# A change to a kernel

A Trainium2 kernel in Tile. Each change is traced through the code before it is run; then its result is given, and at the end why.

## The inputs

From the reference program:

~~~python
D_MODEL = 1024
BATCH = 1
SEQ = 1024
DEPTH = 1
N_GROUPS = 4
GROUP_WIDTH = D_MODEL // N_GROUPS
D_MIX = N_GROUPS * GROUP_WIDTH
CONV_KERNEL = 31
MLA_HEADS = 4
MLA_NOPE = 64
MLA_ROPE = 32
MLA_V = GROUP_WIDTH // MLA_HEADS
MLA_Q_RANK = 192
MLA_KV_RANK = 128
ROPE_BASE = 10000.0
ATTN_BLOCK = 128
POOL_WINDOWS = (2, 4, 8, 16)
POOL_CH = GROUP_WIDTH // len(POOL_WINDOWS)
GMLP_HEADS = 4
GMLP_HEAD_DIM = GROUP_WIDTH // GMLP_HEADS
GMLP_CHUNK = 128
D_FF = 4 * D_MODEL
NORM_EPS = 1e-6
D_CONV_IN = 2 * GROUP_WIDTH
D_MLA_IN = MLA_Q_RANK + MLA_KV_RANK + MLA_ROPE
D_POOL_IN = GROUP_WIDTH
D_GMLP_IN = 2 * GROUP_WIDTH
D_IN = D_CONV_IN + D_MLA_IN + D_POOL_IN + D_GMLP_IN
kernel_name = "hybrid_parallel_head_group_trunk"
_drawn_inputs = setup_inputs
def setup_inputs(seed: int = 0) -> dict:
    key = jax.random.key(seed)
    ks = jax.random.split(key, 24)
    def normal(k, shape, scale):
        return jax.random.normal(k, shape, jnp.float32) * scale
    def gain(k, shape):
        return 1.0 + normal(k, shape, 0.05)
    positions = (jnp.arange(SEQ, dtype=jnp.int32)[None, :]
                 + jax.random.randint(ks[1], (BATCH, 1), 0, 1024, dtype=jnp.int32))
    return {
        'x': normal(ks[0], (BATCH, SEQ, D_MODEL), 1.0),
        'positions': positions,
        'mix_norm_g': gain(ks[2], (DEPTH, D_MODEL)),
        'w_in': normal(ks[3], (DEPTH, D_MODEL, D_IN), D_MODEL ** -0.5),
        'conv_dw_w': normal(ks[4], (DEPTH, CONV_KERNEL, GROUP_WIDTH), CONV_KERNEL ** -0.5),
        'conv_dw_b': normal(ks[5], (DEPTH, GROUP_WIDTH), 0.02),
        'conv_ln_g': gain(ks[6], (DEPTH, GROUP_WIDTH)),
        'conv_ln_b': normal(ks[7], (DEPTH, GROUP_WIDTH), 0.02),
        'conv_pw_w': normal(ks[8], (DEPTH, GROUP_WIDTH, GROUP_WIDTH), GROUP_WIDTH ** -0.5),
        'mla_q_norm_g': gain(ks[9], (DEPTH, MLA_Q_RANK)),
        'mla_w_uq': normal(ks[10], (DEPTH, MLA_Q_RANK, MLA_HEADS * (MLA_NOPE + MLA_ROPE)), MLA_Q_RANK ** -0.5),
        'mla_kv_norm_g': gain(ks[11], (DEPTH, MLA_KV_RANK)),
        'mla_w_ukv': normal(ks[12], (DEPTH, MLA_KV_RANK, MLA_HEADS * (MLA_NOPE + MLA_V)), MLA_KV_RANK ** -0.5),
        'pool_w': normal(ks[13], (DEPTH, len(POOL_WINDOWS), POOL_CH, POOL_CH), POOL_CH ** -0.5),
        'pool_scale': gain(ks[14], (DEPTH, GROUP_WIDTH)),
        'gmlp_norm_g': gain(ks[15], (DEPTH, GROUP_WIDTH)),
        'gmlp_ws': normal(ks[16], (DEPTH, GMLP_HEADS, GMLP_CHUNK, GMLP_CHUNK), GMLP_CHUNK ** -0.5),
        'gmlp_bs': 1.0 + normal(ks[17], (DEPTH, GMLP_HEADS, GMLP_CHUNK), 0.1),
        'group_norm_g': gain(ks[18], (DEPTH, N_GROUPS, GROUP_WIDTH)),
        'w_out': normal(ks[19], (DEPTH, D_MIX, D_MODEL), D_MIX ** -0.5),
        'ffn_norm_g': gain(ks[20], (DEPTH, D_MODEL)),
        'w_ff1': normal(ks[21], (DEPTH, D_MODEL, D_FF), D_MODEL ** -0.5),
        'w_ff2': normal(ks[22], (DEPTH, D_FF, D_MODEL), D_FF ** -0.5),
        'final_norm_g': gain(ks[23], (D_MODEL,)),
    }
def setup_inputs(seed=0):
    import zlib
    import numpy as np
    out = dict(_drawn_inputs(seed))
    spreads = {}
    factors = {'conv_dw_b': 3.403,
     'conv_ln_b': 7.512,
     'mla_q_norm_g': 2.918,
     'pool_scale': 3.129,
     'gmlp_norm_g': 5.846}
    for name, (base, spread) in spreads.items():
        noise = np.random.default_rng([zlib.crc32(name.encode()), seed]).standard_normal(out[name].shape)
        drawn = base * np.exp(spread * noise) if base else spread * noise
        out[name] = __import__('jax').numpy.asarray(drawn.astype(out[name].dtype))
    for name, factor in factors.items():
        out[name] = (out[name] * factor).astype(out[name].dtype)
    return out
~~~

## The kernel

This version passes the check below. Parts that the changes do not touch are left out, as marked.

~~~python
import math
import numpy as np
import concourse.bass as bass
from concourse import mybir
F32 = mybir.dt.float32
F32R = mybir.dt.float32r
BF16 = mybir.dt.bfloat16
I32 = mybir.dt.int32
AF = mybir.ActivationFunctionType
ALU = mybir.AluOpType
AX = mybir.AxisListType
P = 128
NW = 5
NRAW = 2
NB = 8
NM = 2
NPT = (7, 13)
NWARM = 16
T = 1024
NT = T // P
D = 1024
KD = D // P
FF = 4096
NFT = FF // P
GW = 256
CK = 31
NH = 4
EPS = 1e-6
NEG = -(2.0 ** 100)
QK_SCALE = 96 ** -0.5
WINDOWS = (2, 4, 8, 16)
TWO_PI = 2.0 * math.pi
# ... lines 33 to 35 left out
MAGIC = 1.5 * 2.0 ** 23
C_PS = 0
C_LNG = 2
C_LNB = 4
C_DWB = 6
C_QG0 = 8
C_G1 = 9
C_KVG = 10
C_GG = 11
C_BS = 19
C_INVF = 23
C_PHASE = 24
C_PHN = 25
C_SIGN = 26
C_INVW = 27
C_RC = 29
C_DWW = 61
C_MIXG = C_DWW + 2 * CK
C_FFNG = C_MIXG + KD
NCOL = C_FFNG + KD
def trunk_kernel(tc, a):
# ... lines 57 to 61 left out
    with (
        tc.tile_pool(name="sb", bufs=1) as sb,
        tc.tile_pool(name="ps", bufs=1, space=bass.MemoryType.PSUM) as ps,
        tc.tile_pool(name="hbm", bufs=1, space=bass.MemoryType.DRAM) as hbm,
    ):
        _trunk(tc, nc, act, dve, pool, pe, sb, ps, hbm, a)
def _trunk(tc, nc, act, dve, pool, pe, sb, ps, hbm, a):
    LO, HI = slice(0, 64), slice(64, 128)
    PASSES = ((0, 0), (0, 1), (1, 0))
    def const(shape, name, dt=F32):
        return sb.tile(shape, dt, tag=name, name=name)
    BUFS = {"A": 4, "H": 4, "B": NB, "O": 4, "P": 4, "K": 4, "V": 4, "Z": 4}
    def U(tag, name, shape, dt=F32):
        return sb.tile([P] + shape, dt, tag=tag, name=name, bufs=BUFS[tag])
    def pair(tag, name, shape):
        return [U(tag, name + "_h", shape, F32R), U(tag, name + "_l", shape, F32R)]
    class HL:
        def __init__(self, name):
            self.part = [wslot(name + x) for x in "hl"]
        def __getitem__(self, key):
            p, x, c = key
            return self.part[x][p, c]
    def wslot(name):
        return sb.tile([P, 1024], F32R, tag="w", name=name, bufs=2 * NW)
    def M(name, shape):
        return sb.tile([P] + shape, F32, tag="M", name=name, bufs=NM)
    def N(name):
        return sb.tile([P, 512], F32, tag="N", name=name, bufs=1)
    def small(n, name, bufs=2):
        return sb.tile([P, n], F32, tag=name, name=name, bufs=bufs)
    def X(name):
        return ps.tile([P, 1024], F32, tag="X", name=name, bufs=2)
    def W(name):
        return ps.tile([P, 512], F32, tag="W", name=name, bufs=2)
    def K(name):
        return ps.tile([P, 512], F32, tag="K", name=name, bufs=1)
    def O(name):
        return ps.tile([P, 512], F32, tag="O", name=name, bufs=1)
    def split(h, l, src):
        act.activation(h, src, AF.Copy)
        dve.tensor_sub(l, src, h.bitcast(F32))
    def split_scaled(h, l, src, col):
        act.activation(h, src, AF.Copy, scale=col)
        dve.scalar_tensor_tensor(l, src, col, h.bitcast(F32), ALU.mult, ALU.subtract)
    def load_raw(src, n, name):
        raw = sb.tile([P, 1024], F32, tag="raw", name=name, bufs=NRAW)
        nc.sync.dma_start(raw[:, :n], src)
        return raw
    def split_w(raw, n, name, col=None, sub=None):
        w = HL(name)
        if sub is not None and sub is not dve:
# ... lines 113 to 120 left out
        return w
    def load_w(src, n, name, col=None, sub=None):
        return split_w(load_raw(src, n, name + "_raw"), n, name, col, sub)
    def mm3(out, lhs, rhs, start, stop, more=False):
        for i, (x, y) in enumerate(PASSES):
            pe.matmul(out, lhs(x), rhs(y), start=start and i == 0, stop=stop and i == 2, skip_group_check=more)
    def power(out, ssq, n, name, scale, expo):
        ms = small(n, name + "_ms")
        pool.tensor_scalar(ms, ssq, scale, EPS, ALU.mult, ALU.add)
        pool.tensor_tensor(out, ms, expo[:, :n], ALU.pow)
    def rstd(ssq, n, name, scale=1.0):
        rs = small(n, name + "_rs")
        power(rs, ssq, n, name, scale, nhalf)
        return rs
# ... lines 135 to 161 left out
    def load_xT(hf, kk):
        xraw[hf, kk] = U("O", "xraw", [1024])
        nc.sync.dma_start(xraw[hf, kk], a["xT"][hf, kk])
    def split_xT(hf, kk):
        raw = xraw[hf, kk]
        xT[hf][kk] = pair("B", "xT%d%d" % (hf, kk), [2, 512])
        for j in range(2):
            split_scaled(xT[hf][kk][0][:, j, :], xT[hf][kk][1][:, j, :], raw[:, j * 512:(j + 1) * 512],
                         cols[:, C_MIXG + 2 * kk + j:C_MIXG + 2 * kk + j + 1])
    def xk(hf, k, y, lo=0, hi=512):
        return xT[hf][k // 2][y][:, k % 2, lo:hi]
    xin = []
    def load_x(t):
        xin.append(U("V", "xin", [D]))
        nc.sync.dma_start(xin[t], a["x"][t])
# ... lines 177 to 186 left out
    def zmm(b, w, hf, ks=range(KD)):
        for k in ks:
            mm3(b, lambda x: w[:, x, k * P:(k + 1) * P], lambda y: xk(hf, k, y), k == 0, k == KD - 1)
    ycv = [None, None]
    acc = [None, None]
    def conv_gate(i, hf, ba, bg):
        sl = slice(hf * 512, (hf + 1) * 512)
        th = M("th", [512])
        dve.tensor_mul(th, bg, rb[:, sl])
        dve.scalar_tensor_tensor(ycv[i][:, sl], ba, 0.5, rb[:, sl], ALU.mult, ALU.mult)
        act.activation(th, th, AF.Tanh, scale=0.5)
        dve.scalar_tensor_tensor(ycv[i][:, sl], th, 1.0, ycv[i][:, sl], ALU.add, ALU.mult)
    wraw, wcm = [], []
    for i in range(2):
        wraw.append(sb.tile([P, 1024], F32, tag="raw", name="wcm%d_raw" % i, bufs=NRAW))
# ... lines 202 to 255 left out
    def tap0(i, hf):
        if hf == 0:
            acc[i] = U("K", "acc%d" % i, [T])
        sl = slice(hf * 512, (hf + 1) * 512)
        act.activation(acc[i][:, sl], ycv[i][:, sl], AF.Identity,
                       scale=cols[:, C_DWW + i * CK + CK - 1:C_DWW + i * CK + CK], bias=cols[:, C_DWB + i:C_DWB + i + 1])
    def lag(i, k, hf):
        lo, hi = max(k, hf * 512), (hf + 1) * 512
        return cols[:, C_DWW + i * CK + CK - 1 - k:C_DWW + i * CK + CK - k], ycv[i][:, lo - k:hi - k], acc[i][:, lo:hi]
    def pool_taps(hf, n):
        for k in range(1, n + 1):
            c, ya, aa = lag(1, k, hf)
            tap = U("Z", "tap", [512])[:, :ya.shape[1]]
            act.activation(tap, ya, AF.Copy, scale=c)
            pool.tensor_tensor(aa, aa, tap, ALU.add)
    def conv_taps(hf, n):
        todo = [(0, k) for k in range(1, CK)]
        for j, k in enumerate(range(n + 1, CK)):
            todo.insert(2 * j + n + 1, (1, k))
        for i, k in todo:
            c, ya, aa = lag(i, k, hf)
            dve.scalar_tensor_tensor(aa, ya, c, aa, ALU.mult, ALU.add)
# ... lines 278 to 282 left out
    for i in range(2):
# ... lines 284 to 288 left out
        dve.tensor_mul(zp[i], b, rb)
    def addsh(dst, src, sh, rows):
        pool.tensor_tensor(dst[rows, sh:], src[rows, sh:], src[rows, :T - sh], ALU.add)
        pool.tensor_scalar(dst[rows, :sh], src[rows, :sh], 1.0, 0.0, ALU.mult, ALU.add)
    def window_out(win, i):
        rc = small(16, "rc16", 2)
        dve.tensor_mul(rc, win[:, 0:16], cols[:, C_RC + 16 * i:C_RC + 16 * (i + 1)])
        dve.tensor_sub(rc, rc, zp[i][:, 0:16])
        dve.scalar_tensor_tensor(zp[i], win, cols[:, C_INVW + i:C_INVW + i + 1], zp[i], ALU.mult, ALU.subtract)
        dve.tensor_copy(zp[i][:, 0:16], rc)
    ALL = slice(0, P)
# ... lines 300 to 311 left out
    CS = const([P, T], "CS")
# ... lines 313 to 323 left out
    act.activation(CS, ang, AF.Sin, scale=cols[:, C_SIGN:C_SIGN + 1])
    wz = {}
    def z_load(name, s):
        src, width = {"zgm": (a["w_gm"], 512), "zml": (a["w_ml"], 352)}[name]
        wz[name, s] = load_w(src[s], 2 * width, name + str(s))
# ... lines 329 to 349 left out
        rs = rstd(ssq, 1, "gr", 1.0 / GW)
# ... lines 351 to 365 left out
        rs = rstd(ssq, 2, "mr")
# ... lines 367 to 370 left out
    h = [None] * NT
    def load_wo(grp, ct, sub):
        wo[grp, ct] = load_w(a["w_out"][grp * 2 + ct], 1024, "wo%d_%d" % (grp, ct),
                             cols[:, C_GG + grp * 2 + ct:C_GG + grp * 2 + ct + 1], sub)
    def load_h(t):
        h[t] = U("AH"[t // 4], "h%d" % t, [D])
        nc.sync.dma_start(h[t], a["x"][t])
    def col_rstd(b, ss, n, name):
# ... lines 379 to 383 left out
        rs = small(4, name + "_cr")
        pool.tensor_tensor(rs[:, :n], ms[:, :n], nhalf[:, :n], ALU.pow)
        return rs
    def wo_acc(oT, rs, grp, t, name):
        b = X(name)
        for n in range(2):
# ... lines 390 to 393 left out
    def wo_tile(grp, hf, j):
        oT, rs = outs[grp, hf]
        wo_acc(lambda ct, x, lo: oT[x][:, ct, lo:lo + P], rs[:, j:j + 1], grp, 4 * hf + j, "wo")
    def gmlp_chain(hf, wst):
# ... lines 398 to 422 left out
        return oT, rstd(ssq, 4, "ogr", 1.0 / GW)
    def cm_tail(banks, scale_col, oT, name):
        ss = U("VP"[scale_col is None], "ss", [2, 512])
        for ct in range(2):
# ... lines 427 to 437 left out
        banks = []
# ... lines 439 to 459 left out
        rs = rstd(mv.rearrange("p (j c) -> p j c", c=2)[:, :, 1], 2, "lnr")
# ... lines 461 to 481 left out
        banks = []
# ... lines 483 to 507 left out
    def load_ws():
        wsr = load_raw(a["ws"], 640, "wsr")
        ws3 = wsr[:, 0:512].rearrange("p (h i) -> p h i", h=4)
        dve.tensor_mul(ws3, ws3, wsr[:, 512:640].unsqueeze(1).broadcast_to([P, 4, P]))
        return small_w(wsr, 512, "P", "wst")
    def small_w(raw, n, tag, name):
        w = U(tag, name, [2, n], F32R)
        split(w[:, 0], w[:, 1], raw[:, :n])
        return w
# ... lines 517 to 530 left out
    def rope_rows(hd):
        return (HI, LO)[hd % 2]
# ... lines 533 to 539 left out
    def kb_new(hf, hd):
        kb[hf][hd] = U("BK"[hf == 0], "kb%d%d" % (hf, hd), [2, 512], F32R)
        if hd > 1:
            r = rope_rows(hd)
            pool.tensor_scalar(kb[hf][hd][r], kb[hf][hd - 2][r].bitcast(F32), 1.0, 0.0, ALU.mult, ALU.add)
        return kb[hf][hd]
# ... lines 546 to 568 left out
        for c0 in range(0, n, 512):
# ... lines 570 to 600 left out
    def attend(hd, qp, pts):
# ... lines 602 to 604 left out
        for kp in range(nk // 2):
            b = W("ptb")
            diag = kp == nk // 2 - 1
            PT = U("Z", "PT", [2, 512], F32R)
# ... lines 609 to 636 left out
    def att_rstd(qp):
        rsA[qp] = col_rstd(K("ssA"), ssA[0][:, qp * 256:(qp + 1) * 256], 2, "cr")
    def att_tile(t):
        qp, o = t // 2, oA[t // 4]
        wo_acc(lambda ct, x, lo: o[ct][:, x, lo:lo + P], rsA[qp][:, t % 2:t % 2 + 1], 1, t, "woa")
    def h_norm(t):
        jk = M("hjunk", [512]).bitcast(BF16)
        act.activation(jk, h[t], AF.Square, accum_out=ssh[:, t:t + 1])
        power(rs2[:, t:t + 1], ssh[:, t:t + 1], 1, "gr", 1.0 / D, nhalf)
        act.activation(h[t], h[t], AF.Copy, scale=rs2[:, t:t + 1])
    def att_h(t):
        att_tile(t)
        h_norm(t)
    KH = KD // 2
    NPAIR = NFT // 2
    NEARLY = 10
    NCH = 4
    def unit(tag, name):
        return U(tag, name, [2, 512], F32R)
    def low(t):
        return t[:, 1].bitcast(F32)
    def high(t):
        return t[:, 0].bitcast(F32)
    def split_to(t, src):
        split(t[:, 0], t[:, 1], src)
        return t
    hb = {}
    raw_b = {}
    def transposed(hf, ks):
# ... lines 666 to 671 left out
    def hn_T0(kk):
        ks = (2 * kk, 2 * kk + 1)
        for k, (src, col) in zip(ks, transposed(0, ks)):
            t = hb["B11" if k < KH else "B21", k % KH] = unit("BBBK"[kk], "hnT")
            split_scaled(t[:, 0], t[:, 1], src, col)
    def hn_T1(j):
        (b12, g12), (b22, g22) = transposed(1, (j, j + KH))
        r = U("Z", "hb_raw", [1024])
        t1, r22 = r[:, 0:512], r[:, 512:]
        raw_b[j] = U("P", "hb_raw2", [2, 512])
        t2, t3 = raw_b[j][:, 0], raw_b[j][:, 1]
        act.activation(r22, b22, AF.Copy, scale=g22)
        b11 = hb["B11", j]
        dve.scalar_tensor_tensor(t1, b12, g12, high(b11), ALU.mult, ALU.subtract)
        dve.scalar_tensor_tensor(t3, b12, g12, r22, ALU.mult, ALU.subtract)
        dve.tensor_sub(t1, t1, low(b11))
        dve.tensor_sub(t2, r22, t1)
        hb["T1", j] = split_to(unit("BO"[j // 2], "hnT1"), t1)
        hb["B22", j] = split_to(unit("VVKO"[j], "hnB22") if j < 2 else unit("KO"[j // 3], "hnB22"), r22)
    def combine_2(j):
        t2, t3, b21 = raw_b[j][:, 0], raw_b[j][:, 1], hb["B21", j]
        r = sb.tile([P, 512], F32, tag="raw", name="hb_raw4", bufs=NRAW)
        dve.tensor_sub(r, high(b21), t2)
        dve.tensor_add(r, r, low(b21))
        hb["T2", j] = split_to(unit("Z", "hnT2"), t2)
        hb["T3", j] = split_to(unit("VVKO"[j], "hnT3"), t3)
        raw_b[j] = r
    def combine_3(j):
        hb["T4", j] = split_to(unit("P", "hnT4"), raw_b[j])
    def mm_half(b, w, name, start):
        for j in range(KH):
            mm3(b, lambda x: w[:, x, j * P:(j + 1) * P], lambda y: hb[name, j][:, y, :],
                start and j == 0, j == KH - 1, not start)
    def slot(name):
        return wslot(name).rearrange("p (x c) -> p x c", x=2)
    def E(name):
        return sb.tile([P, 512], F32, tag="e", name=name, bufs=1)
    def dram(name, n, dt=F32):
        return hbm.tile([P, n], dt, tag=name, name=name, bufs=1)
    fr = [[dram("fr%d_%d" % (p, i), 1024) for i in range(2)] for p in range(NPAIR)]
    fs = [{q: dram("fs%d_%d" % (p, q), 1024) for q in (0, 1, 3)} for p in range(NPAIR)]
    m1 = [dram("m1_%d" % p, 512) for p in range(NEARLY)]
    def f_out(p, q, b, s, f, stage):
        dve.tensor_add(f, b, s)
        dve.scalar_tensor_tensor(f, f, 0.0, f, ALU.max, ALU.mult)
        pool.dma_start(fr[p][q // 2][:, (q % 2) * 512:(q % 2 + 1) * 512], f)
        if q != 2:
            t = split_to(stage("fst"), f)
            pool.dma_start(fs[p][q], t.rearrange("p x c -> p (x c)").bitcast(F32))
    def load_w1(p, i, tag=None):
        raw = U(tag, "w1_raw", [1024]) if tag else sb.tile([P, 1024], F32, tag="raw", name="w1_raw", bufs=NRAW)
        nc.sync.dma_start(raw, a["w_ff1"][2 * p + i])
        return raw
    hs = [dram("hs%d" % t, D) for t in range(NT // 2)]
    def h_away():
        for t in range(4):
            nc.sync.dma_start(hs[t], h[4 + t])
    def h_back():
        for t in range(4):
            h[4 + t] = U("H", "h_back", [D])
            nc.sync.dma_start(h[4 + t], hs[t])
    def early(p):
        ra = load_w1(p, 0)
        w11 = split_to(slot("w1e"), ra[:, 0:512])
        w12 = split_to(slot("w1e"), ra[:, 512:])
        b = W("ffe")
        mm_half(b, w11, "B11", True)
        s1 = M("s1e", [512])
        act.activation(s1, b, AF.Copy)
        pool.dma_start(m1[p], s1)
        b = W("ffe")
        mm_half(b, w12, "B21", True)
        f_out(p, 0, b, s1, (E, N)[p % 2]("fe"), lambda n: sb.tile([P, 2, 512], F32R, tag="CS", name=n, bufs=1))
    def ff1_pair(p):
        ra, rb_ = load_w1(p, 0, "H"), load_w1(p, 1)
        a11, a12, a21, a22 = ra[:, 0:512], ra[:, 512:], rb_[:, 0:512], rb_[:, 512:]
        b = X("ffxy")
        bx, by = b[:, 0:512], b[:, 512:]
        s1 = E("s1")
        if p < NEARLY:
            nc.sync.dma_start(s1, m1[p])
            if p < 2:
                pe.matmul(bx, hb["B11", 0][:, 0, 0:P], hb["B11", 0][:, 0, :], start=True, stop=True)
            act.activation(bx, s1, AF.Copy)
        else:
            w11 = split_to(slot("w1s"), a11)
        dve.tensor_add(a21, a21, a22)
        dve.tensor_sub(a11, a21, a11)
        ws1 = split_to(slot("w1s"), a21)
        if p >= NEARLY:
            mm_half(bx, w11, "B11", True)
            act.activation(s1, bx, AF.Copy)
        mm_half(by, ws1, "T1", True)
        s5 = N("s5")
        act.activation(s5, by, AF.Copy)
        ws2 = split_to(slot("w1s"), a11)
        if p >= NEARLY:
            w12 = split_to(slot("w1s"), a12)
        dve.tensor_sub(a12, a12, a11)
        mm_half(bx, ws2, "T2", False)
        s2 = M("s2", [512])
        act.activation(s2, bx, AF.Copy)
        if p >= NEARLY:
            bz = W("ffz")
            mm_half(bz, w12, "B21", True)
            f_out(p, 0, bz, s1, s1, slot)
        w22 = split_to(slot("w1s"), a22)
        dve.tensor_sub(a22, a11, a22)
        bv = (K, O)[p % 2]("ffv")
        mm_half(bv, w22, "T4", True)
        s4 = M("s4", [512])
        act.activation(s4, bv, AF.Copy)
        ws3 = split_to(slot("w1s"), a22)
        mm_half(bx, ws3, "T3", False)
        f_out(p, 1, bx, s4, s4, slot)
        f_out(p, 3, bx, s5, s5, slot)
        ws4 = split_to(slot("w1s"), a12)
        mm_half(by, ws4, "B22", False)
        f_out(p, 2, by, s2, s2, slot)
    def f_split(src):
        return [split_to(unit("B", "fop"), x) for x in src]
    def w_split(src):
        return [split_to(slot("w2op"), x) for x in src]
    def f_load(pp, q):
        t = [unit("B", "fop") for p in pp]
        for x, p in zip(t, pp):
            nc.sync.dma_start(x.rearrange("p x c -> p (x c)").bitcast(F32), fs[p][q])
        return t
    def add_h(t, n, b, lo=0, hi=512):
        hs = h[t][:, n * 512 + lo:n * 512 + hi]
        dve.scalar_tensor_tensor(hs, b, rs2[:, t:t + 1], hs, ALU.mult, ALU.add)
    def product(b, fop, wop, start, then, js=range(4)):
        for j in js:
            for i in range(NCH):
                mm3(b[j], lambda x: fop[i][:, x, j * P:(j + 1) * P], lambda y: wop[i][:, y, :],
                    start and i == 0, i == NCH - 1, not start)
            then(j)
    def ff2_chunk(c, last):
        pp = range(NCH * c, NCH * (c + 1))
        fu, wu = [], []
        for p in pp:
            wu.append([U("ZP"[i], "w2_raw", [2, 512]) for i in range(2)])
            nc.sync.dma_start(wu[-1][0].rearrange("p x c -> p (x c)"), a["w_ff2"][2 * p])
        a11 = f_load(pp, 0)
        for i, p in enumerate(pp):
            nc.sync.dma_start(wu[i][1].rearrange("p x c -> p (x c)"), a["w_ff2"][2 * p + 1])
        a12 = f_load(pp, 1)
        for p in pp:
            fu.append([U("KO"[i], "f_raw", [2, 512]) for i in range(2)])
            for i in (1, 0):
                nc.sync.dma_start(fu[-1][i].rearrange("p x c -> p (x c)"), fr[p][i])
        b11, b12 = [w[0][:, 0] for w in wu], [w[0][:, 1] for w in wu]
        b21, b22 = [w[1][:, 0] for w in wu], [w[1][:, 1] for w in wu]
        f11, f12 = [f[0][:, 0] for f in fu], [f[0][:, 1] for f in fu]
        f21, f22 = [f[1][:, 0] for f in fu], [f[1][:, 1] for f in fu]
        xa = [X("ffa") for i in range(2)]
        A = [xa[j // 2][:, (j % 2) * 512:(j % 2 + 1) * 512] for j in range(4)]
        B = [W("ffb0"), W("ffb1"), K("ffb2"), O("ffb3")]
        wop = w_split(b11)
        product(A, a11, wop, True, lambda j: add_h(j, 0, A[j]))
        wop = w_split(b21)
        product(B, a12, wop, True, lambda j: add_h(j, 0, B[j]))
        t2 = []
        for i in range(NCH):
            dve.tensor_sub(f11[i], f11[i], f21[i])
            dve.tensor_add(f21[i], f21[i], f22[i])
            dve.tensor_sub(f22[i], f22[i], f11[i])
            dve.tensor_sub(b11[i], b12[i], b11[i])
            t2.append(U("V", "t2", [512]))
            dve.tensor_sub(t2[i], b22[i], b11[i])
        fop, wop = f_split(f22), w_split(t2)
        product(A, fop, wop, False, lambda j: add_h(j, 1, A[j]))
        for i in range(NCH):
            dve.tensor_sub(f12[i], f12[i], f22[i])
            dve.tensor_sub(b12[i], b22[i], b12[i])
            dve.tensor_sub(b21[i], b21[i], t2[i])
        fop, wop = f_split(f21), w_split(b11)
        product(B, fop, wop, True, lambda j: add_h(4 + j, 1, B[j]))
        fop, wop = f_split(f12), w_split(b22)
        def first(j):
            add_h(j, 1, B[j])
            if last:
                final(j)
        product(B, fop, wop, False, first)
        fop, wop = f_split(f11), w_split(b12)
        product(A, fop, wop, False, lambda j: add_h(4 + j, 1, A[j]))
        fop, wop = f_load(pp, 3), w_split(b21)
        def second(j):
            add_h(4 + j, 0, A[j])
            if last:
                final(4 + j)
        product(A, fop, wop, False, second, range(4 - last))
        if last:
            final_tile(fop, wop, A[3])
    def final_tile(fop, wop, b):
        t = NT - 1
        jk, ssq, ms = M("fjunk2", [512]).bitcast(BF16), small(4, "lnr_ms"), small(4, "ogs")
        pieces = [(512, 1024), (0, 256), (256, 512)]
        for n, (lo, hi) in enumerate(pieces):
            if n:
                for i in range(NCH):
                    mm3(b[:, lo:hi], lambda x: fop[i][:, x, 3 * P:], lambda y: wop[i][:, y, lo:hi],
                        False, i == NCH - 1, True)
                add_h(t, 0, b[:, lo:hi], lo, hi)
            act.activation(jk[:, lo:hi], h[t][:, lo:hi], AF.Square, accum_out=ssq[:, n:n + 1])
            pool.tensor_scalar(ms[:, n:n + 1], ssq[:, n:n + 1], 1.0 / D, epsr[:, t:t + 1] if n == 0 else ms[:, n - 1:n],
                               ALU.mult, ALU.add)
        rs = small(1, "mr_rs")
        pool.tensor_tensor(rs, ms[:, 2:3], nhalf[:, 0:1], ALU.pow)
        for lo, hi in pieces:
            dve.scalar_tensor_tensor(h[t][:, lo:hi], h[t][:, lo:hi], rs, fgain[:, lo:hi], ALU.mult, ALU.mult)
            nc.sync.dma_start(a["out"][t][:, lo:hi], h[t][:, lo:hi])
    def final(t):
        jk = M("fjunk", [512]).bitcast(BF16)
        ssq = small(1, "mssq")
        act.activation(jk, h[t], AF.Square, accum_out=ssq)
        ms, rs = small(1, "mr_ms"), small(1, "mr_rs")
        pool.tensor_scalar(ms, ssq, 1.0 / D, epsr[:, t:t + 1], ALU.mult, ALU.add)
        pool.tensor_tensor(rs, ms, nhalf[:, 0:1], ALU.pow)
        dve.scalar_tensor_tensor(h[t], h[t], rs, fgain, ALU.mult, ALU.mult)
        nc.sync.dma_start(a["out"][t], h[t])
    wst = load_ws()
    pw = small_w(load_raw(a["pool_w"], 256, "pw_raw"), 256, "P", "pw")
    def gmlp(hf):
        outs[3, hf] = gmlp_chain(hf, wst)
# ... lines 897 to 1104 left out
    todo = [lambda j=j: hn_T1(j) for j in range(KH)]
    for j in range(KH):
        todo.append(lambda j=j: combine_2(j))
        todo.append(lambda j=j: combine_3(j))
    for p in range(NEARLY):
        early(p)
        if p >= 1:
            for g in todo[:2 if p > 4 else 1]:
                todo.pop(0)()
    for g in todo:
        g()
    h_away()
    for p in range(NPAIR):
        ff1_pair(p)
    for c in range(NPAIR // NCH):
        if c == NPAIR // NCH - 1:
            fgain = sb.tile([P, D], F32, tag="raw", name="gain_fin", bufs=NRAW)
            nc.sync.dma_start(fgain, a["fin_g"].partition_broadcast(P))
        if c == 0:
            h_back()
        ff2_chunk(c, c == NPAIR // NCH - 1)
def _layout(i):
    f = {k: np.asarray(v) for k, v in i.items()}
    c = np.ascontiguousarray
    w_in = f["w_in"][0]
    def slab(w):
        k, n = w.shape
        return w.reshape(k // P, P, n).transpose(1, 0, 2)
    def cmt(lo):
        return slab(w_in[:, lo:lo + P]).reshape(P, KD * P)
    o = {}
    o["x"] = f["x"][0].reshape(NT, P, D)
# ... lines 1137 to 1165 left out
        lo = (g % 2) * 64
# ... lines 1167 to 1172 left out
    cols = np.zeros((P, NCOL), np.float32)
    def put(c0, v):
        v = np.asarray(v, np.float32).reshape(-1, P).T
        cols[:, c0:c0 + v.shape[1]] = v
# ... lines 1177 to 1189 left out
    cols[:, C_INVF] = np.tile(inv, 8)
    cols[:, C_SIGN] = 1.0
    for lo in (0, 64):
# ... lines 1193 to 1205 left out
def kernel(**inputs):
# ... lines 1207 to 1213 left out
    for name, v in arrays.items():
        feeds["in_" + name] = v
        aps[name] = nc.dram_tensor("in_" + name, v.shape, mybir.dt.from_np(v.dtype), kind="ExternalInput").ap()
    aps["out"] = nc.dram_tensor("out_0", (NT, P, D), F32, kind="ExternalOutput").ap()
# ... lines 1218 to 1222 left out
~~~

## The check

Each version is built for the chip and then run in the instruction-level simulator with its race detector on. The run must end, and the outputs must be finite and agree with the reference within bounds. A version can fail by a data race, a semaphore race, a deadlock, NaN or inf, wrong values, a read of memory that it has not written, or a refusal by the build. The simulator fills memory that was never written with NaN and refuses most reads of bytes that still belong to an earlier tile. Tile gives a tile its slot at its first write; tiles of one tag take their slots in the order in which the code first writes them, while other ready work may be reordered; a deadlock over slots is found when the kernel is built.

## Change 1, to the kernel above

~~~diff
--- before.py
+++ after.py
@@ -649,7 +649,8 @@
         h_norm(t)
     KH = KD // 2
     NPAIR = NFT // 2
-    NEARLY = 10
+    NEARLY = 12
+    AHEAD = 4
     NCH = 4
     def unit(tag, name):
         return U(tag, name, [2, 512], F32R)
@@ -686,15 +687,15 @@
         dve.scalar_tensor_tensor(t3, b12, g12, r22, ALU.mult, ALU.subtract)
         dve.tensor_sub(t1, t1, low(b11))
         dve.tensor_sub(t2, r22, t1)
-        hb["T1", j] = split_to(unit("BO"[j // 2], "hnT1"), t1)
-        hb["B22", j] = split_to(unit("VVKO"[j], "hnB22") if j < 2 else unit("KO"[j // 3], "hnB22"), r22)
+        hb["T1", j] = split_to(unit("V", "hnT1"), t1)
+        hb["B22", j] = split_to(unit("O", "hnB22"), r22)
     def combine_2(j):
         t2, t3, b21 = raw_b[j][:, 0], raw_b[j][:, 1], hb["B21", j]
-        r = sb.tile([P, 512], F32, tag="raw", name="hb_raw4", bufs=NRAW)
+        r = M("hb_raw4", [512])
         dve.tensor_sub(r, high(b21), t2)
         dve.tensor_add(r, r, low(b21))
         hb["T2", j] = split_to(unit("Z", "hnT2"), t2)
-        hb["T3", j] = split_to(unit("VVKO"[j], "hnT3"), t3)
+        hb["T3", j] = split_to(unit("BK"[j // 2], "hnT3"), t3)
         raw_b[j] = r
     def combine_3(j):
         hb["T4", j] = split_to(unit("P", "hnT4"), raw_b[j])
@@ -711,166 +712,272 @@
     fr = [[dram("fr%d_%d" % (p, i), 1024) for i in range(2)] for p in range(NPAIR)]
     fs = [{q: dram("fs%d_%d" % (p, q), 1024) for q in (0, 1, 3)} for p in range(NPAIR)]
     m1 = [dram("m1_%d" % p, 512) for p in range(NEARLY)]
-    def f_out(p, q, b, s, f, stage):
-        dve.tensor_add(f, b, s)
-        dve.scalar_tensor_tensor(f, f, 0.0, f, ALU.max, ALU.mult)
-        pool.dma_start(fr[p][q // 2][:, (q % 2) * 512:(q % 2 + 1) * 512], f)
-        if q != 2:
-            t = split_to(stage("fst"), f)
-            pool.dma_start(fs[p][q], t.rearrange("p x c -> p (x c)").bitcast(F32))
-    def load_w1(p, i, tag=None):
-        raw = U(tag, "w1_raw", [1024]) if tag else sb.tile([P, 1024], F32, tag="raw", name="w1_raw", bufs=NRAW)
-        nc.sync.dma_start(raw, a["w_ff1"][2 * p + i])
-        return raw
+    class Step:
+        def __init__(self, mm, ops=(), sums=(), loads=(), pre=None, post=None, split=None):
+            self.mm, self.ops, self.sums, self.loads = mm, ops, sums, loads
+            self.pre, self.post, self.split = pre, post, split
+            self.now = []
+    class Op:
+        def __init__(self, alloc, src):
+            self.alloc, self.src = alloc, src
+        def hi(self):
+            self.t = self.alloc()
+            act.activation(self.t[:, 0], self.src(), AF.Copy)
+        def lo(self):
+            dve.tensor_sub(self.t[:, 1], self.src(), high(self.t))
+    def run(steps):
+        def prep(k):
+            if k < len(steps):
+                for o in steps[k].ops:
+                    o.hi()
+                for o in steps[k].ops:
+                    o.lo()
+                for f in steps[k].sums:
+                    f()
+        def loads(k):
+            if k < len(steps):
+                for f in steps[k].loads:
+                    f()
+        with tc.manual_schedule():
+            for k in range(2 * AHEAD):
+                loads(k)
+            for k in range(AHEAD):
+                prep(k)
+            for k in range(len(steps) + 1):
+                loads(k + 2 * AHEAD)
+                if k and steps[k - 1].post:
+                    steps[k - 1].post()
+                prep(k + AHEAD)
+                for f in steps[k].now if k < len(steps) else ():
+                    f()
+                if k and steps[k - 1].split:
+                    steps[k - 1].split()
+                if k < len(steps):
+                    if steps[k].pre:
+                        steps[k].pre()
+                    steps[k].mm()
+    def w_slot():
+        return slot("wop")
     hs = [dram("hs%d" % t, D) for t in range(NT // 2)]
     def h_away():
         for t in range(4):
             nc.sync.dma_start(hs[t], h[4 + t])
     def h_back():
         for t in range(4):
-            h[4 + t] = U("H", "h_back", [D])
+            h[4 + t] = U("Z", "h_back", [D])
             nc.sync.dma_start(h[4 + t], hs[t])
-    def early(p):
-        ra = load_w1(p, 0)
-        w11 = split_to(slot("w1e"), ra[:, 0:512])
-        w12 = split_to(slot("w1e"), ra[:, 512:])
-        b = W("ffe")
-        mm_half(b, w11, "B11", True)
-        s1 = M("s1e", [512])
-        act.activation(s1, b, AF.Copy)
-        pool.dma_start(m1[p], s1)
-        b = W("ffe")
-        mm_half(b, w12, "B21", True)
-        f_out(p, 0, b, s1, (E, N)[p % 2]("fe"), lambda n: sb.tile([P, 2, 512], F32R, tag="CS", name=n, bufs=1))
-    def ff1_pair(p):
-        ra, rb_ = load_w1(p, 0, "H"), load_w1(p, 1)
-        a11, a12, a21, a22 = ra[:, 0:512], ra[:, 512:], rb_[:, 0:512], rb_[:, 512:]
-        b = X("ffxy")
-        bx, by = b[:, 0:512], b[:, 512:]
-        s1 = E("s1")
-        if p < NEARLY:
-            nc.sync.dma_start(s1, m1[p])
-            if p < 2:
-                pe.matmul(bx, hb["B11", 0][:, 0, 0:P], hb["B11", 0][:, 0, :], start=True, stop=True)
-            act.activation(bx, s1, AF.Copy)
-        else:
-            w11 = split_to(slot("w1s"), a11)
-        dve.tensor_add(a21, a21, a22)
-        dve.tensor_sub(a11, a21, a11)
-        ws1 = split_to(slot("w1s"), a21)
-        if p >= NEARLY:
-            mm_half(bx, w11, "B11", True)
-            act.activation(s1, bx, AF.Copy)
-        mm_half(by, ws1, "T1", True)
-        s5 = N("s5")
-        act.activation(s5, by, AF.Copy)
-        ws2 = split_to(slot("w1s"), a11)
-        if p >= NEARLY:
-            w12 = split_to(slot("w1s"), a12)
-        dve.tensor_sub(a12, a12, a11)
-        mm_half(bx, ws2, "T2", False)
-        s2 = M("s2", [512])
-        act.activation(s2, bx, AF.Copy)
-        if p >= NEARLY:
-            bz = W("ffz")
-            mm_half(bz, w12, "B21", True)
-            f_out(p, 0, bz, s1, s1, slot)
-        w22 = split_to(slot("w1s"), a22)
-        dve.tensor_sub(a22, a11, a22)
-        bv = (K, O)[p % 2]("ffv")
-        mm_half(bv, w22, "T4", True)
-        s4 = M("s4", [512])
-        act.activation(s4, bv, AF.Copy)
-        ws3 = split_to(slot("w1s"), a22)
-        mm_half(bx, ws3, "T3", False)
-        f_out(p, 1, bx, s4, s4, slot)
-        f_out(p, 3, bx, s5, s5, slot)
-        ws4 = split_to(slot("w1s"), a12)
-        mm_half(by, ws4, "B22", False)
-        f_out(p, 2, by, s2, s2, slot)
-    def f_split(src):
-        return [split_to(unit("B", "fop"), x) for x in src]
-    def w_split(src):
-        return [split_to(slot("w2op"), x) for x in src]
-    def f_load(pp, q):
-        t = [unit("B", "fop") for p in pp]
-        for x, p in zip(t, pp):
-            nc.sync.dma_start(x.rearrange("p x c -> p (x c)").bitcast(F32), fs[p][q])
-        return t
+    def f_whole(p, q, b, s, f):
+        dve.tensor_add(f, b, s)
+        dve.scalar_tensor_tensor(f, f, 0.0, f, ALU.max, ALU.mult)
+        pool.dma_start(fr[p][q // 2][:, (q % 2) * 512:(q % 2 + 1) * 512], f)
+    def f_parts(p, q, f, t):
+        split_to(t, f)
+        pool.dma_start(fs[p][q], t.rearrange("p x c -> p (x c)").bitcast(F32))
+    class Pair:
+        def __init__(self, p):
+            self.p = p
+        def load(self, i, tag=None):
+            t = U(tag, "w1_raw", [1024]) if tag else sb.tile([P, 1024], F32, tag="raw", name="w1_raw", bufs=NRAW)
+            nc.sync.dma_start(t, a["w_ff1"][2 * self.p + i])
+            for j in range(2):
+                setattr(self, "a%d%d" % (i + 1, j + 1), t[:, j * 512:(j + 1) * 512])
+        def op(self, name):
+            return Op(w_slot, lambda: getattr(self, name))
+        def keep(self, name, tile, b):
+            setattr(self, name, tile(name))
+            act.activation(getattr(self, name), b, AF.Copy)
+        def early(self):
+            o1, o2 = self.op("a11"), self.op("a12")
+            def one():
+                self.bx = W("ffe")
+                mm_half(self.bx, o1.t, "B11", True)
+            def one_post():
+                self.keep("m1", lambda n: M(n, [512]), self.bx)
+                pool.dma_start(m1[self.p], self.m1)
+            def two():
+                self.bz = W("ffe")
+                mm_half(self.bz, o2.t, "B21", True)
+            def two_post():
+                self.f = (E, N)[self.p % 2]("fe")
+                f_whole(self.p, 0, self.bz, self.m1, self.f)
+            def two_split():
+                f_parts(self.p, 0, self.f, sb.tile([P, 2, 512], F32R, tag="CS", name="fst", bufs=1))
+            return [Step(one, [o1], loads=[lambda: self.load(0)], post=one_post),
+                    Step(two, [o2], post=two_post, split=two_split)]
+        def bank(self):
+            t = X("ffxy")
+            self.bx, self.by = t[:, 0:512], t[:, 512:]
+        def seed(self):
+            self.bank()
+            if self.p < 2:
+                pe.matmul(self.bx, hb["B11", 0][:, 0, 0:P], hb["B11", 0][:, 0, :], start=True, stop=True)
+            act.activation(self.bx, self.s1, AF.Copy)
+        def load_m1(self):
+            self.s1 = E("s1")
+            nc.sync.dma_start(self.s1, m1[self.p])
+        def sum1(self):
+            dve.tensor_add(self.a21, self.a21, self.a22)
+        def sum2(self):
+            dve.tensor_sub(self.a11, self.a21, self.a11)
+        def sum3(self):
+            dve.tensor_sub(self.a22, self.a11, self.a22)
+        def sum4(self):
+            dve.tensor_sub(self.a12, self.a12, self.a11)
+        def steps(self, nxt):
+            p, whole = self.p, self.p >= NEARLY
+            S = {}
+            def product(name, wop, bank, tok, start, **kw):
+                o = self.op(wop)
+                S[name] = Step(lambda: mm_half(bank(), o.t, tok, start), [o], **kw)
+            def z():
+                self.bz = W("ffz")
+                return self.bz
+            def v():
+                self.bv = (K, O)[p % 2]("ffv")
+                return self.bv
+            def x():
+                return self.bx
+            def y():
+                return self.by
+            def out(q, b, s):
+                return dict(post=lambda: f_whole(p, q, b(), getattr(self, s), getattr(self, s)),
+                            split=lambda: f_parts(p, q, getattr(self, s), slot("fst")))
+            def both():
+                f_whole(p, 1, self.bx, self.s4, self.s4)
+                f_whole(p, 3, self.bx, self.s5, self.s5)
+            def both_split():
+                f_parts(p, 1, self.s4, slot("fst"))
+                f_parts(p, 3, self.s5, slot("fst"))
+            mt = lambda n: M(n, [512])
+            load = [lambda: self.load(0, "H"), lambda: self.load(1)]
+            last = [nxt.sum1] if nxt else []
+            if whole:
+                product("P1", "a11", x, "B11", True, loads=load, pre=self.bank, post=lambda: self.keep("s1", E, self.bx))
+                product("P5", "a21", y, "T1", True, sums=[self.sum2], post=lambda: self.keep("s5", N, self.by))
+                product("P4", "a22", v, "T4", True, post=lambda: self.keep("s4", mt, self.bv))
+                product("P6", "a11", x, "T2", False, sums=[self.sum3], post=lambda: self.keep("s2", mt, self.bx))
+                product("P2", "a12", z, "B21", True, sums=[self.sum4], **out(0, lambda: self.bz, "s1"))
+                order = ("P1", "P5", "P4", "P6", "P2", "P7", "P3")
+            else:
+                product("P5", "a21", y, "T1", True, sums=[self.sum2], loads=load + [self.load_m1], pre=self.seed,
+                        post=lambda: self.keep("s5", N, self.by))
+                product("P6", "a11", x, "T2", False, post=lambda: self.keep("s2", mt, self.bx))
+                product("P4", "a22", v, "T4", True, sums=[self.sum3, self.sum4], post=lambda: self.keep("s4", mt, self.bv))
+                order = ("P5", "P6", "P4", "P7", "P3")
+            product("P7", "a22", x, "T3", False, post=both, split=both_split)
+            product("P3", "a12", y, "B22", False, sums=last,
+                    post=lambda: f_whole(p, 2, self.by, self.s2, self.s2))
+            return [S[n] for n in order]
     def add_h(t, n, b, lo=0, hi=512):
         hs = h[t][:, n * 512 + lo:n * 512 + hi]
         dve.scalar_tensor_tensor(hs, b, rs2[:, t:t + 1], hs, ALU.mult, ALU.add)
-    def product(b, fop, wop, start, then, js=range(4)):
-        for j in js:
+    class Chunk:
+        SPEC = {
+            "M1": ("A", True, 0, "b11", 0, 0), "M2": ("B", True, 1, "b21", 0, 0),
+            "M6": ("A", False, "f22", "t2", 0, 1), "M5": ("B", True, "f21", "b11", 4, 1),
+            "M7": ("A", False, "f11", "b12", 4, 1), "M3": ("B", False, "f12", "b22", 0, 1),
+            "M4": ("A", False, 3, "b21", 4, 0),
+        }
+        def __init__(self, c):
+            pp = [NCH * c + i for i in range(NCH)]
+            self.last = c == NPAIR // NCH - 1
+            self.r = {}
+            def parts(q, tag):
+                def one(i):
+                    t = self.r[q, i] = unit(tag, "fop")
+                    nc.sync.dma_start(t.rearrange("p x c -> p (x c)").bitcast(F32), fs[pp[i]][q])
+                return one
+            def whole(names, tag, src):
+                def one(i):
+                    t = U(tag, "raw_" + names[0], [2, 512])
+                    nc.sync.dma_start(t.rearrange("p x c -> p (x c)"), src(pp[i]))
+                    self.r[names[0], i], self.r[names[1], i] = t[:, 0], t[:, 1]
+                return one
+            self.load = {
+                0: parts(0, "V"), 1: parts(1, "B"), 3: parts(3, "B"),
+                "w1": whole(("b11", "b12"), "H", lambda p: a["w_ff2"][2 * p]),
+                "w2": whole(("b21", "b22"), "P", lambda p: a["w_ff2"][2 * p + 1]),
+                "f1": whole(("f11", "f12"), "K", lambda p: fr[p][0]),
+                "f2": whole(("f21", "f22"), "O", lambda p: fr[p][1]),
+            }
+        def sub(self, d, x, y, i):
+            dve.tensor_sub(self.r[d, i], self.r[x, i], self.r[y, i])
+        def sums(self, name, i):
+            r = self.r
+            if name == "S1":
+                dve.tensor_add(r["f21", i], r["f21", i], r["f22", i])
+            elif name == "T2":
+                if i % 2 == 0:
+                    t = sb.tile([P, 2, 512], F32, tag="raw", name="t2", bufs=NRAW)
+                    r["t2", i], r["t2", i + 1] = t[:, 0], t[:, 1]
+                self.sub("t2", "b22", "b11", i)
+            else:
+                self.sub(*{"S3": ("f11", "f11", "f21"), "S2": ("f22", "f22", "f11"), "S4": ("f12", "f12", "f22"),
+                           "T1": ("b11", "b12", "b11"), "T3": ("b12", "b22", "b12"),
+                           "T4": ("b21", "b21", "t2")}[name], i)
+        def banks(self, which):
+            if which == "A":
+                xa = [X("ffa") for i in range(2)]
+                self.A = [xa[j // 2][:, (j % 2) * 512:(j % 2 + 1) * 512] for j in range(4)]
+            else:
+                self.B = [W("ffb0"), W("ffb1"), K("ffb2"), O("ffb3")]
+        def steps(self, nxt, first):
+            S = {}
+            for m, (bank, start, f, w, t0, half) in self.SPEC.items():
+                wops = [Op(w_slot, lambda w=w, i=i: self.r[w, i]) for i in range(NCH)]
+                fops = [Op(lambda: unit("B", "fop"), lambda f=f, i=i: self.r[f, i]) for i in range(NCH)]
+                def fop(i, f=f, fops=fops):
+                    return self.r[f, i] if isinstance(f, int) else fops[i].t
+                for j in range(4):
+                    def pre(m=m, bank=bank, j=j):
+                        if j == 0 and m in ("M1", "M2"):
+                            self.banks(bank)
+                    def mm(bank=bank, start=start, j=j, fop=fop, wops=wops):
+                        for i in range(NCH):
+                            mm3(getattr(self, bank)[j], lambda x: fop(i)[:, x, j * P:(j + 1) * P],
+                                lambda y: wops[i].t[:, y, :], start and i == 0, i == NCH - 1, not start)
+                    def post(m=m, bank=bank, j=j, t0=t0, half=half):
+                        add_h(t0 + j, half, getattr(self, bank)[j])
+                        if self.last and m in ("M3", "M4"):
+                            final(t0 + j)
+                    if self.last and m == "M4" and j == 3:
+                        mm = lambda fop=fop, wops=wops: final_tile(fop, wops, self.A[3])
+                        post = None
+                    S[m, j] = Step(mm, [wops[j]] + ([] if isinstance(f, int) else [fops[j]]), pre=pre, post=post)
+            def now(m, j, *fs_):
+                S[m, j].now += fs_
+            def mk(name, i, c=self):
+                return lambda: c.sums(name, i)
+            def ld(name, i, c=self):
+                return lambda: c.load[name](i)
+            for j in range(4):
+                if first:
+                    now("M1", j, mk("S3", j), mk("S1", j), mk("T1", j))
+                else:
+                    now("M1", j, mk("S2", j), mk("T1", j))
+                now("M6", j, mk("T3", j))
+                now("M5", j, mk("S4", j))
+                now("M7", j, mk("T4", j))
+                now("M3", j, ld(3, j))
+                if nxt:
+                    now("M6", j, ld(0, j, nxt))
+                    now("M7", j, ld("w1", j, nxt), ld("f2", j, nxt))
+                    now("M3", j, ld("f1", j, nxt))
+                    now("M4", j, ld("w2", j, nxt), ld(1, j, nxt), mk("S3", j, nxt), mk("S1", j, nxt))
             for i in range(NCH):
-                mm3(b[j], lambda x: fop[i][:, x, j * P:(j + 1) * P], lambda y: wop[i][:, y, :],
-                    start and i == 0, i == NCH - 1, not start)
-            then(j)
-    def ff2_chunk(c, last):
-        pp = range(NCH * c, NCH * (c + 1))
-        fu, wu = [], []
-        for p in pp:
-            wu.append([U("ZP"[i], "w2_raw", [2, 512]) for i in range(2)])
-            nc.sync.dma_start(wu[-1][0].rearrange("p x c -> p (x c)"), a["w_ff2"][2 * p])
-        a11 = f_load(pp, 0)
-        for i, p in enumerate(pp):
-            nc.sync.dma_start(wu[i][1].rearrange("p x c -> p (x c)"), a["w_ff2"][2 * p + 1])
-        a12 = f_load(pp, 1)
-        for p in pp:
-            fu.append([U("KO"[i], "f_raw", [2, 512]) for i in range(2)])
-            for i in (1, 0):
-                nc.sync.dma_start(fu[-1][i].rearrange("p x c -> p (x c)"), fr[p][i])
-        b11, b12 = [w[0][:, 0] for w in wu], [w[0][:, 1] for w in wu]
-        b21, b22 = [w[1][:, 0] for w in wu], [w[1][:, 1] for w in wu]
-        f11, f12 = [f[0][:, 0] for f in fu], [f[0][:, 1] for f in fu]
-        f21, f22 = [f[1][:, 0] for f in fu], [f[1][:, 1] for f in fu]
-        xa = [X("ffa") for i in range(2)]
-        A = [xa[j // 2][:, (j % 2) * 512:(j % 2 + 1) * 512] for j in range(4)]
-        B = [W("ffb0"), W("ffb1"), K("ffb2"), O("ffb3")]
-        wop = w_split(b11)
-        product(A, a11, wop, True, lambda j: add_h(j, 0, A[j]))
-        wop = w_split(b21)
-        product(B, a12, wop, True, lambda j: add_h(j, 0, B[j]))
-        t2 = []
-        for i in range(NCH):
-            dve.tensor_sub(f11[i], f11[i], f21[i])
-            dve.tensor_add(f21[i], f21[i], f22[i])
-            dve.tensor_sub(f22[i], f22[i], f11[i])
-            dve.tensor_sub(b11[i], b12[i], b11[i])
-            t2.append(U("V", "t2", [512]))
-            dve.tensor_sub(t2[i], b22[i], b11[i])
-        fop, wop = f_split(f22), w_split(t2)
-        product(A, fop, wop, False, lambda j: add_h(j, 1, A[j]))
-        for i in range(NCH):
-            dve.tensor_sub(f12[i], f12[i], f22[i])
-            dve.tensor_sub(b12[i], b22[i], b12[i])
-            dve.tensor_sub(b21[i], b21[i], t2[i])
-        fop, wop = f_split(f21), w_split(b11)
-        product(B, fop, wop, True, lambda j: add_h(4 + j, 1, B[j]))
-        fop, wop = f_split(f12), w_split(b22)
-        def first(j):
-            add_h(j, 1, B[j])
-            if last:
-                final(j)
-        product(B, fop, wop, False, first)
-        fop, wop = f_split(f11), w_split(b12)
-        product(A, fop, wop, False, lambda j: add_h(4 + j, 1, A[j]))
-        fop, wop = f_load(pp, 3), w_split(b21)
-        def second(j):
-            add_h(4 + j, 0, A[j])
-            if last:
-                final(4 + j)
-        product(A, fop, wop, False, second, range(4 - last))
-        if last:
-            final_tile(fop, wop, A[3])
-    def final_tile(fop, wop, b):
+                if first:
+                    now(*(("M1", 3), ("M2", 0), ("M2", 1), ("M2", 2))[i], mk("T2", i), mk("S2", i))
+                else:
+                    now(*(("M1", 2), ("M1", 3), ("M2", 0), ("M2", 1))[i], mk("T2", i))
+            return list(S.values())
+    def final_tile(fop, wops, b):
         t = NT - 1
         jk, ssq, ms = M("fjunk2", [512]).bitcast(BF16), small(4, "lnr_ms"), small(4, "ogs")
         pieces = [(512, 1024), (0, 256), (256, 512)]
         for n, (lo, hi) in enumerate(pieces):
             if n:
                 for i in range(NCH):
-                    mm3(b[:, lo:hi], lambda x: fop[i][:, x, 3 * P:], lambda y: wop[i][:, y, lo:hi],
+                    mm3(b[:, lo:hi], lambda x: fop(i)[:, x, 3 * P:], lambda y: wops[i].t[:, y, lo:hi],
                         False, i == NCH - 1, True)
                 add_h(t, 0, b[:, lo:hi], lo, hi)
             act.activation(jk[:, lo:hi], h[t][:, lo:hi], AF.Square, accum_out=ssq[:, n:n + 1])
@@ -879,8 +986,12 @@
         rs = small(1, "mr_rs")
         pool.tensor_tensor(rs, ms[:, 2:3], nhalf[:, 0:1], ALU.pow)
         for lo, hi in pieces:
-            dve.scalar_tensor_tensor(h[t][:, lo:hi], h[t][:, lo:hi], rs, fgain[:, lo:hi], ALU.mult, ALU.mult)
+            dve.scalar_tensor_tensor(h[t][:, lo:hi], h[t][:, lo:hi], rs, fin["g"][:, lo:hi], ALU.mult, ALU.mult)
             nc.sync.dma_start(a["out"][t][:, lo:hi], h[t][:, lo:hi])
+    fin = {}
+    def load_gain():
+        fin["g"] = sb.tile([P, D], F32, tag="CS", name="gain_fin", bufs=1)
+        nc.sync.dma_start(fin["g"], a["fin_g"].partition_broadcast(P))
     def final(t):
         jk = M("fjunk", [512]).bitcast(BF16)
         ssq = small(1, "mssq")
@@ -888,7 +999,7 @@
         ms, rs = small(1, "mr_ms"), small(1, "mr_rs")
         pool.tensor_scalar(ms, ssq, 1.0 / D, epsr[:, t:t + 1], ALU.mult, ALU.add)
         pool.tensor_tensor(rs, ms, nhalf[:, 0:1], ALU.pow)
-        dve.scalar_tensor_tensor(h[t], h[t], rs, fgain, ALU.mult, ALU.mult)
+        dve.scalar_tensor_tensor(h[t], h[t], rs, fin["g"], ALU.mult, ALU.mult)
         nc.sync.dma_start(a["out"][t], h[t])
     wst = load_ws()
     pw = small_w(load_raw(a["pool_w"], 256, "pw_raw"), 256, "P", "pw")
@@ -1102,27 +1213,25 @@
         att_h(4)
     dve.tensor_mul(epsr, rs2, rs2)
     dve.tensor_scalar(epsr, epsr, EPS, None, ALU.mult)
-    todo = [lambda j=j: hn_T1(j) for j in range(KH)]
+    pairs = [Pair(p) for p in range(NPAIR)]
+    chunks = [Chunk(c) for c in range(NPAIR // NCH)]
+    steps = [x for p in pairs[:NEARLY] for x in p.early()]
     for j in range(KH):
-        todo.append(lambda j=j: combine_2(j))
-        todo.append(lambda j=j: combine_3(j))
-    for p in range(NEARLY):
-        early(p)
-        if p >= 1:
-            for g in todo[:2 if p > 4 else 1]:
-                todo.pop(0)()
-    for g in todo:
-        g()
-    h_away()
-    for p in range(NPAIR):
-        ff1_pair(p)
-    for c in range(NPAIR // NCH):
-        if c == NPAIR // NCH - 1:
-            fgain = sb.tile([P, D], F32, tag="raw", name="gain_fin", bufs=NRAW)
-            nc.sync.dma_start(fgain, a["fin_g"].partition_broadcast(P))
-        if c == 0:
-            h_back()
-        ff2_chunk(c, c == NPAIR // NCH - 1)
+        steps[7 + 2 * j].now.append(lambda j=j: hn_T1(j))
+        steps[15 + 2 * j].now += [lambda j=j: combine_2(j), lambda j=j: combine_3(j)]
+    steps[2 * NEARLY - AHEAD - 1].now.append(pairs[0].sum1)
+    steps[14].now.append(h_away)
+    for p in pairs:
+        steps += p.steps(pairs[p.p + 1] if p.p + 1 < NPAIR else None)
+    tail = steps[-7:]
+    c0 = chunks[0]
+    for n, name in ((1, "w1"), (2, 0), (3, "w2"), (4, 1), (5, "f1"), (6, "f2")):
+        tail[n].now += [lambda i=i, name=name: c0.load[name](i) for i in range(NCH)]
+    tail[6].now.append(h_back)
+    for c, ch in enumerate(chunks):
+        steps += ch.steps(chunks[c + 1] if c + 1 < len(chunks) else None, c == 0)
+    steps[-20].now.append(load_gain)
+    run(steps)
 def _layout(i):
     f = {k: np.asarray(v) for k, v in i.items()}
     c = np.ascontiguousarray
~~~

### Trace

1. Hunks in order.
- `NEARLY` goes 10 to 12, and `AHEAD = 4` is new.
- T1 moves to tag V, B22 to O, T3 to B/K, and `hb_raw4` to M.
- `Step`, `Op` and `run` are new. They emit everything under `tc.manual_schedule()`: loads 8 steps ahead, operand splits 4 ahead, posts one behind.
- `h_back` moves from H to Z.
- `Pair` replaces `early` and `ff1_pair` (tags raw, H, w, M, N, e, CS; PSUM X, W, K, O).
- `Chunk` replaces `ff2_chunk` (tags V, B, H, P, K, O, w, raw; PSUM X, W, K, O).
- `final_tile` takes closures, and the gain moves from raw to CS.
- The driver becomes one step list, with `now` hooks.

2. Numbering. Early pairs give two steps each: pair p has steps 2p and 2p+1, so 0 to 23 are early. Pair 0's full steps start at 24 (P5, P6, P4, P7, P3), pair 1's at 29, and pair 12's at 24+60=84. Iteration k emits `loads(k + 8)`, the post of k-1, `prep(k + 4)`, now(k), the split of k-1, pre(k), mm(k).

3. Prologue raw slots. `loads(0..7)` emits pairs 0 to 3 into raw, which has `NRAW = 2` slots, before any prep. Does that lock? The third load waits on SP for pair 0's tile, whose readers are prep(0) and prep(1) on ACT and DVE. Those need only pair 0's load, already in front on SP. With a separate order per engine this moves on. The printed lines do not define `manual_schedule`; the per-engine reading is the lenient one here and is used below.

4. hn tiles. B holds B11 0-3, B21 0-1 and T3 0-1, which is 8. K holds B21 2-3 and T3 2-3, which is 4. T1 takes V, B22 takes O, and T4 follows raw_b in P. hn_T1 runs at steps 7, 9, 11, 13 and the combines at 15, 17, 19, 21. At k=15, M carries pair 7's m1 and r; r dies in combine_3, and m1 after k=16 and its DMA. Two slots suffice. `transposed` is left out.

5. Pair 0's first sum. `steps[19].now` runs sum1. Its tiles are loaded by `loads(24)` at k=16, and prep(24) at k=20 reads a21 and then runs sum2. H for this load needs h[4..7] stored, which step 14 puts earlier on SP. The names exist in time.

6. Tag "e". `E` is `bufs=1`. Who writes it for pairs 0 to 11, in code order?
- `self.f = (E, N)[self.p % 2]("fe")` in `two_post`: even pairs use E. Pair p's step 2p+1 posts at k=2p+2, so pair 6 writes at 14, pair 8 at 18, pair 10 at 22.
- `load_m1`: `self.s1 = E("s1")` and its DMA are in the loads of each non-whole pair's P5. For pair 0 that is step 24, emitted by `loads(24)` at k=16.

So the code order is fe_6 (k=14), s1_0 (k=16), fe_8 (k=18), fe_10 (k=22), with s1_1 at k=21. In the old code all early pairs finished before any `E("s1")`, so this interleaving is new.

7. When is s1_0 released? Its only reader is `act.activation(self.bx, self.s1, AF.Copy)` in `seed`, the pre of step 24, emitted at k=24. fe_8, one tag position later with one slot, cannot get the slot before that.

8. Can the seed run without fe_8? fe_8's first write is `dve.tensor_add(f, b, s)` in `f_whole` at k=18, on DVE. Emitted behind it on DVE at k=18 is prep(22): `dve.tensor_sub(self.t[:, 1], ...)`, the low half of pair 11's a11. mm(22) reads that half in `lhs(x)` of PASSES, so PE stops at step 22. For pair 0, `self.p < 2` puts `pe.matmul(self.bx, hb["B11", 0]...)` in front of the ACT copy. That matmul is behind mm(22) on PE, and the copy overwrites the same bank after it. The cycle: fe_8 waits on release of s1_0, which waits on the ACT seed, which waits on the PE matmul of step 24, then mm(22), then the DVE low half of prep(22), then fe_8 on DVE.

9. Could fe_8 take the slot first? SP's load_m1 sits behind `self.load(1)`, whose raw tile waits for pair 10's splits at prep(20) and prep(21), emitted at k=16 and k=17, so s1_0's DMA may be late. Yet tiles of one tag are first written in code order, and s1_0 comes before fe_8. Lateness does not swap them. A second brake is independent of DVE order: bz_8 in W is held until fe_8 reads it. W has 2 slots, so with bz_8 stuck only one is left; mm(18) uses it and mm(19) needs bz_8's slot, so PE stops at step 19. The seed matmul is behind that too.

10. Does N do the same? s5 of pair 0 is written at k=25, while pair 11's `fe` on N comes at k=24. That order is clean. After the early part, E only waits forward: s1_1's DMA waits for seed at 24, s1_2's for 29. SP delay there gives no cycle.

11. FF2 hooks, checked briefly.
- M1,j reads the old b11 at prep, four steps before T1. T2_0 at (M1,3) precedes prep of (M6,0) at (M2,0). S3 precedes S1 and S2. T3 at M6 precedes M7's prep at M5. T4 at M7 precedes M4's prep at M3. The algebra matches the removed sums.
- B: fs1 4 + M6 4 = 8, and later groups replace groups already read. w: 4 current + 4 next of 10.
- tail loads: K for f1 waits on P7, O for f2 on P3; neither product needs a later SP load.
- The last chunk: M3 is each h[j]'s last add and M4 each h[4+j]'s, so `final` sees whole rows. `load_gain` at steps[-20] is (M6,0), before them.

12. Weighing. The FF2 rewrite and the moved tags show no value fault. The single-slot tag "e" gives s1_0 to a reader at step 24 while pairs 8 and 10 still need E at iterations 18 and 22 in front of that reader. This closes through DVE and PE order, and also through the two W banks, so it does not hang on timing. The forecast is a slot deadlock, found when the kernel is built, before any number is produced.

Verdict before the run: it deadlocks (chance of passing: 8 in 100).

### Result

The version deadlocked.

~~~text
DeadlockException: Deadlock detected!
Tile w1_raw_4538 (needed by I-4539, InstDMACopy from kernel.py::781) is waiting for a slot of tag 'raw' of pool 'sb' (bufs=2); all of that tag's slots are held by w1_raw_4333, w1_raw_4396.
Tile ffe_4498 (needed by I-4499, InstMatmult from kernel.py::126) is waiting for a slot of tag 'W' of pool 'ps' (bufs=2); all of that tag's slots are held by ffe_4442, ffe_4466.
Tile fe_4455 (needed by I-4456, InstTensorTensor from kernel.py::770) is waiting for a slot of tag 'e' of pool 'sb' (bufs=1); all of that tag's slots are held by s1_4398.
If the tiles on a line above must be live at the same time, raise bufs= for their tag or give some of them another tag.
  line 1327, in kernel: with _tile.TileContext(nc, schedule_with_timeline_sim=True) as tc:
~~~

## Trying a fix

Steps 6 to 9 of the trace found it: s1_4398 is pair 0's `load_m1`, holding the one `e` slot until the seed; fe_4455 is pair 8's; ffe_4498 finds both W banks held, and w1_raw_4538 is only queued behind. Pair 1's load likewise precedes pair 10's `fe`.

~~~diff
--- before.py
+++ after.py
@@ -799,5 +799,5 @@
                 mm_half(self.bz, o2.t, "B21", True)
             def two_post():
-                self.f = (E, N)[self.p % 2]("fe")
+                self.f = N("fe")
                 f_whole(self.p, 0, self.bz, self.m1, self.f)
             def two_split():
~~~

With every early `fe` on N, E serves only s1, each load of which waits for an earlier seed. N holds fe_0 to fe_11 in order, two iterations apart; each is freed by its own split and DMA, and fe_11 at k=24 precedes s5 at k=25. No SBUF is added. A second fault may still hide in the moved tags, the left-out definitions or the FF2 steps, which have not been reached; the recount of their slots finds no cycle. Chance of passing: 76 in 100.

The patched version passed the check.

The run confirms that `fe` on N for all early pairs breaks the cycle, and the check found no second fault; the patched version was not run on a chip. The patch cures the fault. It gives up the E/N alternation in all twelve early pairs, though only pairs 8 and 10 collide. Emitting the `load_m1` of pairs 0 and 1 later, after k=22, is another place, which was not tried. "E serves only s1, each load of which waits for an earlier seed": pair 0's load waits for none.

## Why change 1 failed

The rule that decides the case is in the check's text: tiles of one tag are first written in the order in which the code writes them. With one slot, a later request therefore cannot pass an earlier tile, however late that tile's reader comes. In the kernel before the change, the code wrote every `early(p)` tile before any `E("s1")`, so no early tile could stand behind an `s1`.

On a chip. The build stops while the instructions are being ordered, so no program exists and nothing reaches a chip.

The trace in hindsight. The forecast was right, and by the real cause; steps 6 to 9 decided it. Step 9's W chain is the one printed: two banks held, a third tile waiting. Step 8's route through the low half of `prep(22)` is real in code order, but the message names it only indirectly, through a raw tile that likely belongs to pair 11.

Step 9 left out a link where it says that mm(19) needs bz_8's slot. Either W slot would do, and mm(18)'s stays full only because its ACT copy stands behind pair 8's `f_parts`, which reads the blocked tile. The conclusion of step 9 holds.

Step 10 is wrong about s1_1. By step 6's own order it comes at k=21, inside the early part and between fe_8 and fe_10, so its DMA waits for fe_8 to be released and not only for the seed at 24. It would also hold the slot until the seed at 29, while fe_10 at k=22 needs it and that seed's ACT copy stands behind the `f_parts` that reads fe_10. That is a second cycle of the same kind.

Step 3 rested on a guess about `manual_schedule`, and step 4 left `transposed` open. The message shows that `s1` took the slot before the later `fe`. The patched version keeps the tags of step 4 and the hooks of step 11 and passed, so the check bore out neither as a fault.

To carry over. When loads are hoisted ahead of the steps that read them, list every first write of each tag, the single-buffer tags first, in the new emission order, with the step of its last reader. A tile taken early and read late must not enclose another request for that slot on which its reader depends. With more slots the same holds once all of them are held by tiles that wait in this way.
